# A change to a kernel

A Trainium2 kernel in Tile. Each change is traced through the code before it is run; then its result is given, and at the end why.

## The inputs

From the reference program:

~~~python
D_MODEL = 1024
BATCH = 1
SEQ = 1024
DEPTH = 1
DEC_BATCH = 1
DEC_SEQ = 64
PAST_LEN = 128
CHUNK = 64
HEAD_DIM = 64
N_HEADS_A = 8
N_HEADS_IDX = 4
IDX_DIM = 64
TOPK_MAX = 256
IDX_QBLK = CHUNK
IDX_SCALE = (IDX_DIM * N_HEADS_IDX) ** -0.5
N_HEADS_B = 8
BAND_CHUNKS = 8
REL_BACK = 128
REL_SIZE = REL_BACK + CHUNK
T5_BUCKETS = 32
T5_MAX_DIST = 128
D_FF = 2816
LN_EPS = 1e-5
NEG_INF = -1e30
WIDTH_A = N_HEADS_A * HEAD_DIM
WIDTH_B = N_HEADS_B * HEAD_DIM
IN_SIZES = (WIDTH_A, WIDTH_A, WIDTH_A, N_HEADS_IDX * IDX_DIM, IDX_DIM, N_HEADS_IDX,
            WIDTH_B, WIDTH_B, WIDTH_B, D_MODEL, D_MODEL)
N_IN = sum(IN_SIZES)
kernel_name = 'chunk_stream_dsa_band_hybrid'
_drawn_inputs = setup_inputs
def setup_inputs(seed: int = 0) -> dict:
    key = jax.random.key(seed)
    ks = jax.random.split(key, 24)
    f32 = jnp.float32
    beta = (8.0 * DEPTH) ** -0.25
    band = min(BAND_CHUNKS * CHUNK, PAST_LEN)
    def nrm(k, shape, scale):
        return jax.random.normal(k, shape, f32) * scale
    col_scale = jnp.concatenate([jnp.full((s,), beta if i in (2, 8) else 1.0, f32)
                                 for i, s in enumerate(IN_SIZES)])
    return {
        'x_prompt': nrm(ks[0], (BATCH, SEQ, D_MODEL), 1.0),
        'x_sample': nrm(ks[1], (DEC_BATCH, DEC_SEQ, D_MODEL), 1.0),
        'cache_k_a': nrm(ks[2], (DEPTH, DEC_BATCH, PAST_LEN, N_HEADS_A, HEAD_DIM), 1.0),
        'cache_v_a': nrm(ks[3], (DEPTH, DEC_BATCH, PAST_LEN, N_HEADS_A, HEAD_DIM), 1.0),
        'cache_kidx_a': nrm(ks[4], (DEPTH, DEC_BATCH, PAST_LEN, IDX_DIM), 1.0),
        'cache_k_b': nrm(ks[5], (DEPTH, DEC_BATCH, band, N_HEADS_B, HEAD_DIM), 1.0),
        'cache_v_b': nrm(ks[6], (DEPTH, DEC_BATCH, band, N_HEADS_B, HEAD_DIM), 1.0),
        't5_bias': nrm(ks[7], (N_HEADS_A, T5_BUCKETS), 0.5),
        'ln1_g': 1.0 + nrm(ks[8], (DEPTH, D_MODEL), 0.05),
        'ln1_b': nrm(ks[9], (DEPTH, D_MODEL), 0.02),
        'ffn1_wi': nrm(ks[10], (DEPTH, D_MODEL, 2 * D_FF), D_MODEL ** -0.5),
        'ffn1_wo': nrm(ks[11], (DEPTH, D_FF, D_MODEL), beta * D_FF ** -0.5),
        'ln2_g': 1.0 + nrm(ks[12], (DEPTH, D_MODEL), 0.05),
        'ln2_b': nrm(ks[13], (DEPTH, D_MODEL), 0.02),
        'w_in': nrm(ks[14], (DEPTH, D_MODEL, N_IN), D_MODEL ** -0.5) * col_scale,
        'rel_bias_b': nrm(ks[15], (DEPTH, N_HEADS_B, REL_SIZE), 0.5),
        'w_branch_a': nrm(ks[16], (DEPTH, WIDTH_A, D_MODEL), beta * WIDTH_A ** -0.5),
        'w_branch_b': nrm(ks[17], (DEPTH, WIDTH_B, D_MODEL), beta * WIDTH_B ** -0.5),
        'w_out': nrm(ks[18], (DEPTH, D_MODEL, D_MODEL), beta * D_MODEL ** -0.5),
        'ln3_g': 1.0 + nrm(ks[19], (DEPTH, D_MODEL), 0.05),
        'ln3_b': nrm(ks[20], (DEPTH, D_MODEL), 0.02),
        'ffn2_wi': nrm(ks[21], (DEPTH, D_MODEL, 2 * D_FF), D_MODEL ** -0.5),
        'ffn2_wo': nrm(ks[22], (DEPTH, D_FF, D_MODEL), beta * D_FF ** -0.5),
    }
def setup_inputs(seed=0):
    import zlib
    import numpy as np
    out = dict(_drawn_inputs(seed))
    spreads = {}
    factors = {'t5_bias': 4.072,
     'ln1_b': 2.735,
     'ln2_b': 2.719,
     'rel_bias_b': 6.227,
     'w_branch_b': 3.021,
     'ln3_b': 2.95}
    for name, (base, spread) in spreads.items():
        noise = np.random.default_rng([zlib.crc32(name.encode()), seed]).standard_normal(out[name].shape)
        drawn = base * np.exp(spread * noise) if base else spread * noise
        out[name] = jnp.asarray(drawn.astype(out[name].dtype))
    for name, factor in factors.items():
        out[name] = (out[name] * factor).astype(out[name].dtype)
    return out
~~~

## The kernel

This version passes the check below. Parts that the changes do not touch are left out, as marked.

~~~python
from contextlib import ExitStack
import numpy as np
import concourse.bass as bass
import concourse.tile as tile
from concourse import mybir
from concourse._compat import with_exitstack
import concourse._compat as _compat
def _quiet(msg, *args, **kwargs):
    pass
_compat.warn_once_per_call_stack = _quiet
_compat.log.warn_once_per_call_stack = _quiet
try:
    bass.log.warn_once_per_call_stack = _quiet
except Exception:
    pass
F32 = mybir.dt.float32
F32R = mybir.dt.float32r
BF = mybir.dt.bfloat16
F16 = mybir.dt.float16
I32 = mybir.dt.int32
U16 = mybir.dt.uint16
AF = mybir.ActivationFunctionType
OP = mybir.AluOpType
P = 128
D = 1024
KT = D // P
SEQ = 1024
DEC = 64
PAST = 128
NT = SEQ + DEC
NK = SEQ + PAST + DEC
TB = [384, 384, 320]
TO = [0, 384, 768]
DFF = 2816
NF = DFF // P
GROUPS = [3, 3, 4, 4, 4, 4]
RING = 5
HEADS = 8
TOPK = 256
TOPK_S = (PAST + DEC) // 4
ALPHA = float(2.0 ** 0.25)
EPS = 1e-5
GATES_B, GATES_A = [2,4,3,3],[0,0,0]
UNITS = (((0, 1), (2, 3)), ((4, 5), (6, 7)), ((8,),))
BANKS_S = 3
BANKS_T = 5 - BANKS_S
WH = 2.0
WP = 1.0
WD = 2.0
LEAD = 400.0
AGAIN = 4000.0
SLACK = 1500.0
# ... lines 53 to 58 stand in the diff
    return [(0, TO[2], SEQ - TO[2]), (SEQ - TO[2], SEQ + PAST, DEC)]
class Stream:
    def __init__(self, gen, rate):
        self.gen, self.rate, self.credit, self.done = gen, rate, 0.0, False
    def step(self):
        if not self.done:
            try:
                next(self.gen)
            except StopIteration:
                self.done = True
    def tick(self):
        self.credit += self.rate
        while self.credit >= 1.0 and not self.done:
            self.credit -= 1.0
            self.step()
    def finish(self):
        while not self.done:
            self.step()
def halves(x):
    return x.bitcast(U16).rearrange("p (n two) -> p n two", two=2)
def is_ap(x):
    return isinstance(x, bass.AP)
class Timed:
    def __init__(self, plan, name, real):
        self._plan, self._name, self._real = plan, name, real
    def __getattr__(self, op):
        real, plan, name = getattr(self._real, op), self._plan, self._name
        def call(*args, **kw):
            r = real(*args, **kw)
            aps = [x for x in args if is_ap(x)]
            outs, ins = aps[:1], aps[1:]
            for k, x in kw.items():
                if is_ap(x):
                    (outs if k in ("out", "accum_out") else ins).append(x)
            plan.count(name, op, outs, ins, args, kw)
            return r
        return call
class Plan:
    LAT = 130.0
    def __init__(self, nc):
        self.t = dict(pe=0.0, act=0.0, dve=0.0, pool=0.0, sync=0.0)
        self.wr, self.rd, self.queues, self.last = {}, {}, {e: {} for e in ("act", "dve", "pool", "pe", "any")}, 0.0
        self.dma, self.table = 0.0, 0
        self.tensor, self.scalar = Timed(self, "pe", nc.tensor), Timed(self, "act", nc.scalar)
        self.vector, self.gpsimd = Timed(self, "dve", nc.vector), Timed(self, "pool", nc.gpsimd)
        self.sync = Timed(self, "sync", nc.sync)
    TABLES = {AF.Exp: 1, AF.Silu: 2, AF.Sqrt: 3, AF.Sigmoid: 4}
    def cost(self, e, op, outs, ins, args, kw):
        n = outs[0].free_size()
        if e == "pe":
            if op == "transpose":
                return max(27, 0.833 * n)
            return (max(256, n) if ins[0].dtype == F32R else max(384, 4 * n)) / 2.4 + 2.5
        psum = any(x.space == bass.MemoryType.PSUM for x in ins)
        if e == "act":
            t = self.TABLES.get(args[2])
            load = t is not None and t != self.table
            self.table = t or self.table
            extra = (is_ap(kw.get("bias")) or is_ap(kw.get("scale"))) + ("accum_out" in kw)
            return (51 if psum else 93) + 0.833 * n + 93 * extra + 1283 * load
        if e == "dve":
            if op == "memset":
                return 8 + n
# ... lines 122 to 128 stand in the diff
    @staticmethod
    def region(x):
        step, size = x.ap[0][0], mybir.dt.size(x.dtype)
        if x.space == bass.MemoryType.DRAM or not step:
            return 0, 1 << 40, 0, 1 << 40
        p, lo = divmod(x.offset, step)
        return p, p + x.ap[0][1], lo * size, (lo + 1 + sum((n - 1) * st for st, n in list(x.ap)[1:])) * size
    def after(self, e, aps, writes=False):
        t = 0.0
        for x in aps:
            k = x.tensor.name
            for d in (self.wr, self.rd) if writes else (self.wr,):
                if k in d:
                    p0, p1, lo, hi = self.region(x)
                    for (q0, q1, l, h), end, by in d[k]:
                        if p0 < q1 and q0 < p1 and lo < h and l < hi:
                            t = max(t, end + (0.0 if by == e and (e == "pe" or writes) else self.LAT))
        return t
    @staticmethod
    def note(d, k, r, end, e, same):
        old = d.get(k, ())
        d[k] = [x for x in old if not (r[0] <= x[0][0] and x[0][1] <= r[1] and r[2] <= x[0][2] and x[0][3] <= r[3]
                                       and (same is None or x[2] == same) and x[1] <= end)] + [(r, end, e)]
    def count(self, e, op, outs, ins, args, kw):
        dma = op == "dma_start"
        start = max(self.t[e], self.after(e, ins), self.after(e, outs, True))
        if dma:
            self.t[e] = start + (1038 if e == "pool" else 60)
            self.dma = max(self.dma, start + 1400) + 4 * outs[0].size() / 360.0
            e, end = "dma", self.dma + 300
        else:
            end = self.t[e] = start + self.cost(e, op, outs, ins, args, kw)
            self.last = end
        for x in ins:
            self.note(self.rd, x.tensor.name, self.region(x), end, e, e)
        for x in outs:
            self.note(self.wr, x.tensor.name, self.region(x), end, e, None)
    def follow(self, new, old):
        x = [(end, e) for d in (self.wr, self.rd) for _, end, e in d.get(old, ())]
        if x:
            self.rd[new] = [((0, 1 << 40, 0, 1 << 40),) + max(x)]
    def done_with(self, name):
        return max((x[1] for d in (self.wr, self.rd) for x in d.get(name, ())), default=0.0) + self.LAT
    def task(self, e, queue, fn, deps=(), prio=5, gate=None, reads=(), at=0.0, when=None, slack=0.0):
        t = Task()
        t.some = e if isinstance(e, tuple) else ()
        e = "any" if t.some else e
        t.e, t.fn, t.deps, t.prio, t.gate, t.reads, t.at, t.when, t.end = e, fn, list(deps), prio, gate, reads, at, when, None
        t.slack = slack
        self.queues[e].setdefault(queue, []).append(t)
        return t
    def chain(self, name, gen, prio=9):
        def go(prev):
            x = next(gen, None)
            if x is None:
                return
            if isinstance(x, list):
                prev = [self.task(e, name, fn, prev, prio) for e, fn in x]
                x = next(gen)
            e, at = x if isinstance(x, tuple) else (x, 0.0)
            t = self.task(e, name, None, prev, prio, None, (), at)
            t.fn = lambda: go([t])
        go([])
    def start(self, t):
        if any(d.end is None for d in t.deps) or (t.gate is not None and not t.gate()):
            return None
        reads = t.reads() if callable(t.reads) else t.reads
        r = max([t.at, t.when() if t.when else 0.0, self.after("any" if t.some else t.e, reads)] + [d.end + self.LAT for d in t.deps])
        if t.some:
            t.e = min(t.some, key=lambda x: max(r, self.t[x[0]]) + x[1])[0]
        return max(r + LEAD, self.t["pe"]) if t.e == "pe" else max(r, self.t[t.e])
    def advance(self, idle=False):
        some = False
        while True:
            best, now = None, self.t["pe"]
            for e, qs in self.queues.items():
                for name, q in qs.items():
                    if not q:
                        continue
                    s = self.start(q[0])
                    if s is None or (s > now and not idle):
                        continue
                    key = (s + q[0].slack, q[0].prio)
                    if best is None or key < best[0]:
                        best = (key, s, q)
# ... lines 214 to 249 left out
def tile_trunk(ctx, tc, a):
# ... lines 251 to 298 left out
    def free_slot():
        free = [t for t in slots if t not in holder or holder[t] in finished]
        return min(free, key=lambda t: holder.get(t, -1)) if free else None
# ... lines 302 to 352 left out
    def add(ap, fn, cols=1024, pool=False, blocks=(0, 1, 2)):
# ... lines 354 to 362 left out
    def add_joint(items, before=None, after=None, cols=1024, pool=False, drop=()):
# ... lines 364 to 410 left out
    def layer_norm(b, Y, ACC, gi, tmp, put, room=None):
# ... lines 412 to 465 left out
        def root():
            r = z["r"] = tmp.tile([P, 4], F32, name="rstd", tag="rstd", bufs=3)
            for m, c in parts:
                nc.scalar.activation(r[:m, c], z["v"][:m, c], AF.Sqrt, bias=epst[:m])
# ... lines 470 to 481 left out
        def scale(k):
# ... lines 483 to 488 left out
        for k in range(KT):
            if room is None:
                t1 = plan.task("dve", f"ln_n{b}", lambda k=k: scale(k), [t_bc], 3)
# ... lines 492 to 496 left out
    def last_norm(d, b, Y, ACC, tmp, room, put):
# ... lines 498 to 525 left out
        def squares(k):
# ... lines 527 to 531 left out
            if EARLY < k < KT - 1:
                z["tr"] = plan.task(shared(n), "z_r", lambda e: rest(k, e),
                                    [z["t", k - 1], z["t", k]] + ([z["tr"]] if k > EARLY + 1 else []), 3, None, [Y[k, b]])
# ... lines 535 to 568 left out
        def root():
            nc.scalar.activation(z["q"][:m, :4], z["q"][:m, :4], AF.Sqrt, bias=epst[:m])
# ... lines 571 to 580 left out
        t_d = plan.task("pe", "z", begin, [z["tr"]], 1, two)
# ... lines 582 to 599 left out
    def put_split(X, alloc, keep=None):
        def put(k, b, y, bias, t0):
            n = TB[b]
            def plus_bias(e, out):
                if e == "act":
                    nc.scalar.activation(out, y[:, :n], AF.Identity, bias=bias)
                else:
                    nc.vector.tensor_scalar(out, y[:, :n], bias, None, op0=OP.add)
# ... lines 608 to 618 left out
            def lo(e):
                x = X[k, b]
                if keep is None:
                    nc.vector.scalar_tensor_tensor(x[:, 1, :n], y[:, :n], bias, x[:, 0, :n].bitcast(F32),
# ... lines 623 to 817 left out
    def start():
        roles.update(mm=[0, 1, 2, 3, 4], ln=[5, 6, 7])
        zero, p = G1.tmp.tile([P, 512], BF, name="zero", tag="silu", bufs=5), bank("ln")
# ... lines 821 to 850 left out
    Z, A = Bag(), Bag()
# ... lines 852 to 906 left out
    def index_scores():
        zp, KIW, KH, QI, WI = Z.zp, Z.KIW, Z.KH, Z.QI, Z.WI
        for t0 in range(0, 9, 4):
# ... lines 910 to 913 left out
            for t in range(t0, min(9, t0 + 4)):
                m = P if t < 8 else DEC
                nc.scalar.activation(WI[:m, t, :], p[:m, (t - t0) * P + 64:(t - t0) * P + 68], AF.Copy,
                                     scale=1.0 / 16.0)
        Z.rl, Z.ix, Z.at, Z.have = 0, 0, 0, set()
        Z.sc = Z.left.tile([P, 2, SEQ], F32, name="sc")
        for i in (8, 2, 3, 4, 5, 6, 7):
            scores_of(i)
    def scores_of(i):
        zp, KH, QI, WI = Z.zp, Z.KH, Z.QI, Z.WI
        m, n, base = shape_of(i)
        box = Bag()
        for c0 in range(0, n, 512):
            for h in range(4):
                def piece(c0=c0, h=h, b=Bag()):
                    cn = min(512, n - c0)
                    def qk():
                        Z.ix += 1
                        b.p = bank("ix")
                        kk, qc = slice(base + c0, base + c0 + cn), slice(i * P, i * P + m)
                        for y in range(2):
                            nc.tensor.matmul(b.p[:m, :cn], QI[h][:, qc], KH[:, y, kk], start=y == 0, stop=y == 1)
                    def relu():
                        Z.ix -= 1
                        Z.rl += 1
                        b.r = Z.left.tile([P, 512], F32, name="rl", tag="rl", bufs=2)
                        nc.scalar.activation(b.r[:m, :cn], b.p[:m, :cn], AF.Relu)
                    def add_in():
                        Z.rl -= 1
                        if c0 == 0 and h == 0:
                            box.sc = Z.sc[:, Z.at % 2]
                            Z.at += 1
                        sc = box.sc
                        if h == 0:
                            nc.vector.tensor_scalar(sc[:m, c0:c0 + cn], b.r[:m, :cn], WI[:m, i, h:h + 1], 0.0,
                                                    op0=OP.mult, op1=OP.add)
                        else:
                            nc.vector.scalar_tensor_tensor(sc[:m, c0:c0 + cn], b.r[:m, :cn], WI[:m, i, h:h + 1],
                                                           sc[:m, c0:c0 + cn], op0=OP.mult, op1=OP.add)
                        if h == 3 and c0 + cn == n:
                            if i < 8:
                                nc.vector.memset(sc[:64, n - 64:n], NEG)
                            nc.gpsimd.dma_start(sc_d[:m, i * SEQ:i * SEQ + n], sc[:m, :n])
                            Z.have.add(i)
                            for c in list(TOPKS):
                                if Z.have.issuperset(TOPKS[c][0]):
                                    plan.chain("topk" + c, topk(c, TOPKS.pop(c)), 6.0)
                    t1 = plan.task("pe", "iqk", qk, [Z.cached], 5, lambda: Z.ix < 5, [QI[h], KH],
                                   when=bank_of("ix"))
                    t2 = plan.task("act", "irelu", relu, [t1], 5, lambda: Z.rl < 2)
                    plan.task("dve", "iadd", add_in, [t2], 5, None, [WI])
                piece()
    TOPKS = dict(a=((7, 8), (6,)), b=((4, 3), (5, 2)))
    def begin_scores():
        assert holder["i1"] in finished
        close("keep1")
        mk = pool(open_("mk"), "mk")
        A.mk = {i: mk.tile([P, shape_of(i)[1]], BF, name=f"mk{i}") for i in (8, 2, 3, 4, 5, 6, 7)}
        Z.left = pool(open_("idx2"), "idx2")
        A.sc = A.sel.tile([P, 2, SEQ + PAST + DEC], F32, name="scores", tag="w_i1")
        A.junk = A.sel.tile([P, SEQ], BF, name="junk")
        roles.update(mm=[0, 1, 2], ix=[3, 4, 5, 6, 7])
        index_scores()
    jobs.append(begin_scores)
    add_gates(2 - 1)
    jobs.append(lambda: slots.pop("i0"))
    add_gates(1)
    def to_attention():
        finish_streams()
        plan.until(lambda: not plan.busy("iqk", "irelu", "iadd"))
        assert holder["i0"] in finished
        close("idx")
        close("idx2")
        roles.update(mm=[0, 1], s=[2, 3, 4][:BANKS_S], t=[4, 5, 6][BANKS_S - 2:], o=[7])
        Z.zp = ap_ = A.p = pool(open_("att"), "att")
        A.tp = pool(open_("band"), "band")
        A.far = A.tp.tile([P, 448], BF, name="far")
        nc.gpsimd.memset(A.far, 0.0)
        nc.gpsimd.memset(A.far[64:, :64], NEG)
    jobs.append(to_attention)
    def topk(c, batches):
        for batch in batches:
# ... lines 996 to 1002 stand in the diff
            all_ = A.sc[:, "ab".index(c)]
# ... lines 1004 to 1028 stand in the diff
                m, n, _ = shape_of(i)
# ... lines 1030 to 1039 stand in the diff
                nc.vector.tensor_scalar(mask, x, 0.0, 0.0, op0=OP.is_ge, op1=OP.add, accum_out=cnt[:m, j:j + 1])
                nc.vector.tensor_scalar(sg[:, j:j + 1], cnt[:, j:j + 1], float(k), 2.0, op0=OP.is_ge, op1=OP.mult)
                yield "dve"
            nc.vector.tensor_scalar(sg, sg, -1.0, None, op0=OP.add)
            nc.vector.tensor_tensor(kp, sg, cc, op=OP.mult)
            nc.vector.tensor_tensor(kp, kp, dd, op=OP.add)
            def magnitude(j, m, x):
                nc.vector.tensor_scalar(x, x, sg[:m, j:j + 1], 0.0, op0=OP.mult, op1=OP.max)
            for j, i, m, n, x, mask in sc:
                magnitude(j, m, x)
                yield "dve"
                nc.vector.tensor_copy(mask.bitcast(U16), halves(x)[:, :, 1])
                yield "dve"
# ... lines 1053 to 1062 stand in the diff
                key = mask.bitcast(U16)
                magnitude(j, m, x)
                yield "dve"
                nc.vector.scalar_tensor_tensor(key, key, Th[:m, j:j + 1], halves(x)[:, :, 0],
                                               op0=OP.is_equal, op1=OP.mult)
                yield "dve"
            yield from search(16)
            load()
            yield "dve"
            nc.vector.tensor_scalar(ih, Th, 65536.0, None, op0=OP.mult)
            nc.vector.tensor_copy(il, t)
            nc.vector.tensor_tensor(ih, ih, il, op=OP.bitwise_or)
            nc.vector.tensor_tensor(T, ih.bitcast(F32), sg, op=OP.mult)
            yield "dve", plan.t["pe"] + AGAIN
            for j, i, m, n, x, mask in sc:
                k = TOPK if i < 8 else TOPK_S
                yield "dve"
                nc.vector.tensor_scalar(mask, x, T[:m, j:j + 1], 0.0, op0=OP.is_gt, op1=OP.add,
                                        accum_out=cnt[:m, j:j + 1])
                yield "dve"
                nc.vector.tensor_scalar(cnt[:, j:j + 1], cnt[:, j:j + 1], -1.0, float(k), op0=OP.mult, op1=OP.add)
                yield "dve"
                nc.vector.tensor_scalar(x, x, T[:m, j:j + 1], None, op0=OP.is_equal)
                yield "dve"
                cum = A.junk.bitcast(F16)[:m, :n]
                nc.vector.tensor_tensor_scan(cum, x, x, 0.0, op0=OP.add, op1=OP.max)
                nc.vector.scalar_tensor_tensor(x, cum, cnt[:m, j:j + 1], x, op0=OP.is_le, op1=OP.mult)
                yield "dve"
                nc.vector.tensor_scalar(x, x, 1.0, -NEG, op0=OP.subtract, op1=OP.mult)
                yield "dve"
                nc.vector.scalar_tensor_tensor(mask, mask, -NEG, x, op0=OP.mult, op1=OP.add)
                yield "dve"
    pairs = {}
    def new_pair(br, p):
        def go():
            plan.until(lambda: len(A.open) < 2)
            ap_ = A.p
            t = Bag()
            t.k = ap_.tile([P, 2, NK], F32R, name="k2", tag="k2", bufs=2)
            t.q = ap_.tile([P, 2, NT], F32R, name="q2", tag="q2", bufs=2)
            t.ql = ap_.tile([P, NT], F32R, name="ql", tag="ql", bufs=2)
            t.v = ap_.tile([P, 10, 256], F32R, name="v2", tag="v2", bufs=2)
            t.bt = ap_.tile([P, 2, 256], F32, name="bt", tag="bt", bufs=2)
            z, users = new_z()
            kc = z[:, :2 * PAST].rearrange("p (x c) -> p x c", x=2)
            nc.sync.dma_start(t.bt.rearrange("p h c -> p (h c)"), bt_d[br][:, p * 512:(p + 1) * 512])
            nc.sync.dma_start(kc[:, 0], a["ckT"][br * 512 + p * P:br * 512 + (p + 1) * P])
            nc.sync.dma_start(kc[:, 1], a["cv"][br * P:(br + 1) * P, p * P:(p + 1) * P])
            t.vs, t.ready = [], []
            put_k(t, [(0, SEQ, PAST)], kc[:, 0], users)
            hi, lo = put_v(t, 8, P, kc[:, 1:2, :])
            t1 = plan.task("act", "vhi", hi, (), 3, None, [z])
            t2 = plan.task("dve", "vlo", lo, [t1], 3)
            t.vs += [t1, t2]
            users += [t1, t2]
            pairs[br, p] = t
        return go
    HALF = [(slice(h * 64, h * 64 + 64), slice(64 - h * 64, 128 - h * 64)) for h in range(2)]
    zs = []
    def new_z():
        if len(zs) > 1:
            plan.until(lambda: all(t.end is not None for t in zs[-2]))
        zs.append([])
        return A.p.tile([P, 384], F32, name="z", tag="z", bufs=2), zs[-1]
    def put_k(t, cols, z, users):
        n = sum(m for _, _, m in cols)
        for h, (mine, other) in enumerate(HALF):
            def hi(e, mine=mine, h=h):
                for c, k, m in cols:
                    if e == "act":
                        nc.scalar.activation(t.k[mine, h, k:k + m], z[mine, c:c + m], AF.Copy)
                    else:
                        nc.vector.tensor_copy(t.k[mine, h, k:k + m], z[mine, c:c + m])
            def lo(e, mine=mine, other=other, h=h):
                for c, k, m in cols:
                    of(e).tensor_tensor(t.k[other, h, k:k + m], z[mine, c:c + m],
                                        t.k[mine, h, k:k + m].bitcast(F32), op=OP.subtract)
            t1 = plan.task((("act", 93 + 0.84 * n), ("dve", WD * (69 + 0.52 * n))), "khi", hi, (), 3, None, [z])
            t2 = plan.task(adders(n), "klo", lo, [t1], 3)
            t.ready += [t1, t2]
# ... lines 1143 to 1166 left out
    def f_q(br, p):
        def fn(b, w):
# ... lines 1169 to 1175 left out
            nc.scalar.activation(raw, ps[:, :n], AF.Copy, scale=0.125)
# ... lines 1177 to 1227 left out
    def add_unit(br, p, h, tiles_):
# ... lines 1229 to 1233 left out
        def scores(i):
# ... lines 1235 to 1251 left out
            def piece(x, c0, c1):
# ... lines 1253 to 1262 left out
                def largest():
                    for s0, s1 in ((c0, min(c1, near)), (max(c0, near), c1)):
# ... lines 1265 to 1274 left out
                        nc.vector.tensor_tensor_reduce(box.w[:m, s0 - lo:s1 - lo], b.ps[:m, s0 - c0:s1 - c0], plus,
                                                       -1.0, BIG if box.mx is None else box.mx[:m], OP.add, OP.min,
                                                       accum_out=nm[:m])
# ... lines 1278 to 1284 left out
            def exp():
                box.sm = ap_.tile([P, 1], F32, name="sm", tag="sm", bufs=12)
                nc.scalar.activation(box.w[:m, :n], box.w[:m, :n], AF.Exp, bias=box.mx[:m], scale=-1.0,
                                     accum_out=box.sm[:m])
            def inv():
                nc.vector.reciprocal(box.sm[:m], box.sm[:m])
            def norm():
                nc.scalar.activation(box.w[:m, :n], box.w[:m, :n], AF.Copy, scale=box.sm[:m])
# ... lines 1293 to 1301 left out
        order = sorted(ks, key=lambda kt: (-len(ks[kt]), kt))
# ... lines 1303 to 1403 left out
    def to_dsa():
# ... lines 1405 to 1409 left out
        A.dgb = A.tp.tile([P, 256], BF, name="dgb")
# ... lines 1411 to 1428 left out
    add(last_gate, f_last_gate, pool=True)
# ... lines 1430 to 1478 left out
    def fetch(order, tag, bufs, load):
        order, ready = list(order), {}
        def ask(key):
            while key not in ready or (order and len(ready) < bufs):
# ... lines 1483 to 1485 left out
            return ready.pop(key)
# ... lines 1487 to 1564 left out
    def put_out(k, b, y, bias, t0):
        n = TB[b]
        def out(e):
            g = lnp[:, 4, k:k + 1]
            if e == "act":
                nc.scalar.activation(y[:, :n], y[:, :n], AF.Identity, bias=lnp[:, 5, k:k + 1], scale=g)
# ... lines 1571 to 1601 left out
def _layout(i):
# ... lines 1603 to 1614 left out
    off = {"qa": 0, "ka": 512, "va": 1024, "qi": 1536, "ki": 1792, "wi": 1856, "qb": 1860, "kb": 2372,
           "vb": 2884, "ga": 3396, "gb": 4420}
    col = lambda n, k: w[:, off[n]:off[n] + k]
    z = np.concatenate([col("ki", 68), np.zeros((1024, 60), np.float32), col("qi", 256),
                        col("ka", 512), col("qa", 512), col("kb", 512), col("qb", 512),
# ... lines 1620 to 1637 left out
def kernel(**inputs):
# ... lines 1639 to 1656 left out
    ka, kb, ki = g["o_ka"].T, g["o_kb"].T, g["o_ki"].T
    va, vb = g["o_va"].T, g["o_vb"].T
    return (c(y[:SEQ])[None], c(y[SEQ:])[None],
            heads(ka[:SEQ], 8), heads(va[:SEQ], 8), c(ki[:SEQ])[None, None],
            heads(kb[512:SEQ], 8), heads(vb[512:SEQ], 8),
            heads(ka[SEQ:], 8), heads(va[SEQ:], 8), c(ki[SEQ:])[None, None],
            heads(np.concatenate([g["o_ckb"], kb[SEQ:]]), 8), heads(np.concatenate([g["o_cvb"], vb[SEQ:]]), 8))
~~~

## The check

Each version is built for the chip and then run in the instruction-level simulator with its race detector on. The run must end, and the outputs must be finite and agree with the reference within bounds. A version can fail by a data race, a semaphore race, a deadlock, NaN or inf, wrong values, a read of memory that it has not written, or a refusal by the build. The simulator fills memory that was never written with NaN and refuses most reads of bytes that still belong to an earlier tile. Tile gives a tile its slot at its first write; tiles of one tag take their slots in the order in which the code first writes them, while other ready work may be reordered; a deadlock over slots is found when the kernel is built.

## Change 1, to the kernel above

~~~diff
--- before.py
+++ after.py
@@ -53,6 +53,7 @@
 EARLY = 3
 NEG = -1e30
 BIG = 3e38
+BIG_COUNT = 1e6
 def token_cols(b):
     if b < 2:
         return [(0, TO[b], TB[b])]
@@ -122,7 +123,7 @@
             if op in ("tensor_scalar", "tensor_copy") and "accum_out" not in kw and not psum:
                 return 69 + 0.52 * n + 61 * any(is_ap(x) and x.free_size() == 1 for x in args[2:])
             if op == "tensor_scalar" and args[1].dtype == U16:
-                return 130 + 0.52 * n
+                return 131 + 1.042 * n
             scalar = any(is_ap(x) and x.free_size() == 1 for x in args[1:])
             return 69 + 1.042 * n + 61 * (scalar and op != "reciprocal")
         return 30 + 0.85 * n if op == "memset" else 146 + 2.106 * n
@@ -996,7 +997,7 @@
             nb = len(batch)
             small = lambda name, dt=F32: A.sel.tile([P, 2], dt, name=name + c, tag=name + c)[:, :nb]
             cnt, kp, sg, cc, dd, T = (small(x) for x in ("cnt", "kp", "sg", "cc", "dd", "T"))
-            t, tr, kb = (small(x) for x in ("t", "tr", "kb"))
+            t, tr, kb, nn = (small(x) for x in ("t", "tr", "kb", "nn"))
             tm, Th = cc, dd
             ih, il = small("ih", I32), small("il", I32)
             sc, at = [], 0
@@ -1004,25 +1005,31 @@
             def load():
                 for j, i, m, n, x, _ in sc:
                     nc.sync.dma_start(x, sc_d[:m, i * SEQ:i * SEQ + n])
-            def reach(j, m, n, key, x):
-                nc.vector.tensor_scalar(x.bitcast(BF)[:, :n], key, tr[:m, j:j + 1], 0.0, op0=OP.is_ge, op1=OP.add,
-                                        accum_out=cnt[:m, j:j + 1])
+            def below(j, m, n, key, x):
+                if by_act(j):
+                    nc.scalar.activation(x.bitcast(BF)[:, :n], key, AF.Sign, bias=tr[:m, j:j + 1], scale=-1.0,
+                                         accum_out=cnt[:m, j:j + 1])
+                else:
+                    nc.vector.tensor_scalar(x.bitcast(BF)[:, :n], key, tr[:m, j:j + 1], 0.0, op0=OP.is_lt, op1=OP.add,
+                                            accum_out=cnt[:m, j:j + 1])
+            def by_act(j):
+                return j == 0
             def counts():
-                return [("dve", lambda a=(j, m, n, mask.bitcast(U16), x): reach(*a)) for j, i, m, n, x, mask in sc]
+                return [("act" if by_act(j) else "dve", lambda a=(j, m, n, mask.bitcast(U16), x): below(*a))
+                        for j, i, m, n, x, mask in sc]
             def search(bits):
-                nc.vector.memset(t, 0.0)
-                nc.vector.memset(tr, float(1 << (bits - 1)))
+                nc.vector.memset(tr, float(1 << (bits - 1)) - 0.5)
                 for bit in range(bits - 1, -1, -1):
                     yield counts()
                     if bit:
                         nc.vector.tensor_scalar(tm, tr, float(-(1 << (bit - 1))), None, op0=OP.add)
                     yield "dve"
-                    nc.vector.tensor_tensor(kb, cnt, kp, op=OP.is_ge)
+                    nc.vector.tensor_tensor(kb, cnt, kp, op=OP.is_le)
                     yield "dve"
                     if bit:
                         nc.vector.scalar_tensor_tensor(tr, kb, float(1 << bit), tm, op0=OP.mult, op1=OP.add)
                     else:
-                        nc.vector.tensor_scalar(kb, kb, -1.0, None, op0=OP.add)
+                        nc.vector.tensor_scalar(kb, kb, -0.5, None, op0=OP.add)
                         yield "dve"
                         nc.vector.tensor_tensor(t, tr, kb, op=OP.add)
             for j, i in enumerate(batch):
@@ -1030,10 +1037,11 @@
                 x, at = all_[:m, at:at + n], at + n
                 sc.append((j, i, m, n, x, A.mk[i][:m]))
                 k, half = TOPK if i < 8 else TOPK_S, (n + 1) / 2
-                nc.gpsimd.memset(cc[:, j:j + 1], k - half)
-                nc.gpsimd.memset(dd[:, j:j + 1], half)
+                nc.gpsimd.memset(cc[:, j:j + 1], (half - k) * (2.0 if by_act(j) else 1.0))
+                nc.gpsimd.memset(dd[:, j:j + 1], n - half * (2.0 if by_act(j) else 1.0))
+                nc.gpsimd.memset(nn[:, j:j + 1], float(n))
             load()
-            nc.gpsimd.memset(cnt, 0.0)
+            nc.gpsimd.memset(cnt, BIG_COUNT)
             yield "dve", plan.t["pe"] + 5000
             for j, i, m, n, x, mask in sc:
                 k = TOPK if i < 8 else TOPK_S
@@ -1053,10 +1061,11 @@
             yield from search(15)
             yield "dve"
             nc.vector.tensor_copy(Th, t)
-            nc.vector.tensor_scalar(tr, t, 1.0, None, op0=OP.add)
+            nc.vector.tensor_scalar(tr, t, 0.5, None, op0=OP.add)
             yield counts()
             yield "dve"
             nc.vector.tensor_tensor(kp, kp, cnt, op=OP.subtract)
+            nc.vector.tensor_tensor(kp, kp, nn, op=OP.add)
             load()
             yield "dve", plan.t["pe"] + AGAIN
             for j, i, m, n, x, mask in sc:
~~~

### Trace

1. The diff in order.
 - `BIG_COUNT = 1e6`: a new constant.
 - `Plan.cost` for a U16 `tensor_scalar`: planner time only.
 - `nn`: a new [P, 2] F32 tile in `A.sel`, tags "nna" and "nnb".
 - `reach` becomes `below`. Column j=0 runs on ScalarE with `AF.Sign`, and j=1 runs on VectorE with `is_lt`. Both write `x.bitcast(BF)` and `cnt[:m, j]`.
 - `counts()` now names two engines.
 - `search`: the memset of `t` is gone, `tr` starts 0.5 lower, the test is `is_le`, and the last step adds -0.5.
 - `cc`, `dd` have new constants, `nn` is filled, and `cnt` is preset to 1e6.
 - After `search(15)`: `tr = t + 0.5`, and `kp` gains `+ nn`.

2. Does a count of smaller keys decide the same thing? Let G be the number of keys at or above integer c, and K the old threshold. The old test was G >= K. With tr = c - 0.5, VectorE returns B = n - G, so the test must be B <= n - K. ScalarE computes Sign(tr - key) summed, which is B - G = 2B - n, so its test must be cnt <= n - 2K. No key equals a half-integer, so Sign never sees zero. Keys reach 65535 and tr 65534.5; both, and their difference, are exact in fp32.

3. Do `cc` and `dd` give those thresholds? half = (n+1)/2, and the old K is k for sg=1 and n+1-k for sg=-1.
 - VectorE column: cc = half-k, dd = n-half. sg=1 gives n-k. sg=-1 gives n-2·half+k = k-1 = n-(n+1-k).
 - ScalarE column: cc = n+1-2k, dd = n-(n+1) = -1. sg=1 gives n-2k. sg=-1 gives 2k-n-2 = n-2(n+1-k).
 For n=1024, k=256 on ScalarE: 512 and -514; the formulas require 512 and 1024-2·769 = -514. The signs and scales match.

4. Run the search with bits=15. The first tr = 16383.5, bit=14, tm = tr-8192 = 8191.5. kb=1 gives 16384+8191.5 = 24575.5; kb=0 gives 8191.5. Both are candidate minus 0.5. In the middle at bit=7, tm = tr-64, and tr becomes tr+64 or tr-64. At bit=1, tm = tr-1, and tr becomes tr+1 or tr-1. At bit=0, kb-0.5 is ±0.5, so t is c when the test holds and c-1 otherwise. Thus t is an integer, suitable for `tensor_copy(il, t)` and the `is_equal` against `Th`. The 16-bit run differs only in its start, 32767.5.

5. Is `t` ever read before a write, now that its memset is gone? Its readers are `tensor_copy(Th, t)` and `tensor_copy(il, t)`, each after a completed search. `nc.vector.tensor_tensor(t, tr, kb, op=OP.add)` at bit 0 writes all partitions of the nb columns before either one.

6. Between the searches: `tr = t + 0.5` makes B the number of keys at most t, so n-B is the old count at t+1. The old K becomes K-(n-B). VectorE needs n-K+(n-B), which is kp-cnt+n. ScalarE needs n-2K+2(n-B); with cnt = 2B-n, kp-cnt+n is n-2K+2n-2B. The same single formula serves both columns.

7. What happens on partitions 64..127 for i=8 (m=64, j=1)? `below` writes only `cnt[:m]`, so those rows keep 1e6 throughout. sg becomes +1 there. kb = 1e6 <= kp is 0 each time, and t descends to 0. After the first search kp becomes about -1e6, and kb is again 0. ih = 0 then, so T = 0·1, which is finite. A preset of 0 could have driven Th to 32767 and made a NaN pattern; `nc.gpsimd.memset(cnt, BIG_COUNT)` rules that out. The later `cnt` rewrite gives a finite -1e6+k there. Column 0 holds batches 7, 6, 4 and 5, all with m=128.

8. Emission order under `chain`. A list makes one task per engine, each with the same `prev`, since the comprehension finishes before `prev` is rebound. Then `next(gen)` runs at once and emits `tensor_scalar(tm, tr, ...)` before the counts. That reads `tr` and writes `cc`'s tile, whose last reader, the `kp` multiply, was emitted before the search. The following "dve" task has both counts as deps, and `start` returns None while any `d.end is None`. So `kb` from `cnt` is emitted after both the ScalarE and the VectorE count, on the first, middle and last bits alike. The recurrence's next write to `tr` also comes after both reads.

9. Cross-engine hazards: ScalarE reads `tr` and `mask` and writes `x` and `cnt` column 0; VectorE wrote the inputs and reads the result. These are tile accesses emitted in data order, including `accum_out`, so Tile places RAW and WAR waits on them. The two columns own disjoint ranges of `all_` (7 takes 0..1023, 8 takes 1024..1215), and `cnt` bytes differ. The scratch in `x` is spent: its high halves were copied into `mask`, or its low halves consumed, and `load()` refills it later, waiting on both engines as writers. An in-order ScalarE queue has no cycle here, because every wait points to earlier emitted work.

10. Is each operand legal? ScalarE gets a U16 SBUF input, an fp32 [P,1] bias, an immediate scale -1, a BF output and an F32 accumulator output; the Trainium skill's pages on ScalarE and its activation tables give func(scale·in+bias) and an fp32 accumulator added along the free dimension. The ±1 outputs are exact in BF. `exp` uses a fresh `box.sm` in the same manner, so the accumulator output needs no seed. Sign is listed in the precision table of the ScalarE page; its table set is not named there, and the compiler inserts loads. VectorE compares in fp32, so a half-integer scalar works against U16. In `Plan.cost`, `args[2]` is AF.Sign, positional, giving no table entry and no error.

11. `nn` lifetime: gpsimd writes all 128 partitions of each used column before `kp + nn`. For the next batch the tag is reused only after that add, which is earlier in program order, whatever the slot count. Growth is two small tags; the pool total is left out. Queue helpers such as `busy` are left out too, but every ScalarE count has a waiting "dve" successor in the chain.

12. Weighing: the algebra closes in both units, and the unused rows stay finite. The riskiest new access is the ScalarE accumulator write to `cnt[:, 0]` read by the VectorE `is_le`; it is closed by the shared deps in `prev = [self.task(e, name, fn, prev, prio) for e, fn in x]` together with Tile's tracking. The remaining doubt lies in Sign on U16 and unseen pool space. The forecast is a pass.

Verdict before the run: it passes the check (chance of passing: 89 in 100).

### Result

The version passed the check. It also gave the right result on a Trainium2 chip.

## Why change 1 passed

A near version produced NaN or inf:

~~~text
NonfiniteError: iha_7648 has 64 nan elements, 25%
~~~

From that version to this one:

~~~diff
--- before.py
+++ after.py
@@ -54,4 +54,5 @@
 NEG = -1e30
 BIG = 3e38
+BIG_COUNT = 1e6
 def token_cols(b):
     if b < 2:
@@ -1041,5 +1042,5 @@
                 nc.gpsimd.memset(nn[:, j:j + 1], float(n))
             load()
-            nc.gpsimd.memset(cnt, 0.0)
+            nc.gpsimd.memset(cnt, BIG_COUNT)
             yield "dve", plan.t["pe"] + 5000
             for j, i, m, n, x, mask in sc:
~~~

Tile 8 has m=64, and `below` writes only `cnt[:m, j:j + 1]`, while `kb`, `tr`, `t`, `kp` and `ih` are computed on all 128 rows. In column 1, rows 64 to 127 therefore run the search on the preset alone. Because the test is now `op=OP.is_le`, a small preset says yes.

With preset 0, taking n=192 and k=48, `sg` is -1 and `kp` is -48.5+95.5=47. The test 0 <= 47 holds at every bit, so `Th` reaches 32767. Then `kp` is 47-0+192=239 and the 16-bit search ends at 65535. `ih` becomes 32767·65536 OR 65535, which is 0x7FFFFFFF, and `ih.bitcast(F32)` reads that as NaN. The near version's message fits: 64 rows of one column out of 128×2=256 elements is 25%, in `iha`.

`nc.gpsimd.memset(cnt, BIG_COUNT)` reverses this. `sg` is +1 and `kp` is 144, so the test fails at every bit and `t` ends at 0. `kp` then becomes -999664, the test still fails, `ih` is 0 and `T` is 0. On the rows that are used, the constants in `cc` and `dd` match both count forms. The deciding rule comes from the code; the message confirms its effect.

The trace in hindsight. The forecast was right. Step 7 decided it: it followed the rows that `below` never writes and named the preset that keeps them finite. It also foresaw `Th` at 32767 with preset 0, which the near version's message bears out.

Step 8 is false in "whose last reader, the `kp` multiply": that holds for the first bit of the first search only. Afterwards the last reader of that tile is the `scalar_tensor_tensor` that builds `tr` from `tm`, also emitted earlier. Step 5's list of the readers of `t` is incomplete: `nc.vector.tensor_scalar(tr, t, 0.5, None, op0=OP.add)` reads it too, also after a completed search, so its conclusion stands.

The result settles two open doubts, `AF.Sign` on U16 input and pool space. The column ranges in step 9 rest on `shape_of`, which is left out.

To carry over. When a counting search flips its comparison from at-least to at-most, run it by hand on the rows that the counts never write, and check that their preset still fails the new test, because the final bit pattern is read as a float.
